# A change to a kernel

A Trainium2 kernel in raw Bass. Each change is traced through the code before it is run; then its result is given, and at the end why.

## The inputs

From the reference program:

~~~python
D_MODEL = 1024
BATCH = 1
SEQ = 256
DEPTH = 2
EPS = 1e-6
MIX_W = 512
N_BRANCH = 4
A_HEADS = 4
A_V_DIM = MIX_W // A_HEADS
A_QK_DIM = A_V_DIM // 2
ATTN_Q_BLOCK = 128
B_HEADS = 4
B_HEAD_DIM = MIX_W // B_HEADS
MOBA_BLOCK = 256
MOBA_TOPK = 3
MOBA_Q_CHUNK = 16
C_WIDTH = MIX_W
C_GROUPS = 8
C_GROUP_DIM = C_WIDTH // C_GROUPS
C_CONV = 4
LRU_C = 8.0
D_HEADS = 4
D_HEAD_DIM = MIX_W // D_HEADS
D_CONV = 4
DELTA_CHUNK = 64
IN_SIZES = (MIX_W, MIX_W, MIX_W,
            MIX_W, MIX_W, MIX_W,
            C_WIDTH, C_WIDTH,
            MIX_W, MIX_W, MIX_W, MIX_W,
            D_HEADS, D_HEADS)
IN_COLS = sum(IN_SIZES)
FFN_DENSE = 2816
N_EXPERTS = 8
TOP_K = 2
FFN_EXPERT = 3584
N_DENSE = (DEPTH + 1) // 2
N_MOE = DEPTH // 2
kernel_name = "hybrid_gated_parallel_mixers_moe"
~~~

The reference program's inputs, by name, type and shape:

~~~text
x: float32 [1, 256, 1024]
norm_mix: float32 [2, 1024]
norm_ffn: float32 [2, 1024]
norm_final: float32 [1024]
w_in: float32 [2, 1024, 6152]
lam_q1: float32 [2, 64]
lam_k1: float32 [2, 64]
lam_q2: float32 [2, 64]
lam_k2: float32 [2, 64]
a_subln: float32 [2, 128]
c_conv_w: float32 [2, 4, 512]
c_conv_b: float32 [2, 512]
c_w_a: float32 [2, 8, 64, 64]
c_b_a: float32 [2, 8, 64]
c_w_x: float32 [2, 8, 64, 64]
c_b_x: float32 [2, 8, 64]
c_lambda: float32 [2, 512]
d_conv_w: float32 [2, 4, 1536]
d_A_log: float32 [2, 4]
d_dt_bias: float32 [2, 4]
d_norm: float32 [2, 128]
w_gate: float32 [2, 1024, 4, 1024]
b_gate: float32 [2, 4, 1024]
w_branch: float32 [2, 4, 512, 1024]
w_out: float32 [2, 1024, 1024]
ffn_w1: float32 [1, 1024, 2816]
ffn_w3: float32 [1, 1024, 2816]
ffn_w2: float32 [1, 2816, 1024]
router: float32 [1, 1024, 8]
moe_w1: float32 [1, 8, 1024, 3584]
moe_w3: float32 [1, 8, 1024, 3584]
moe_w2: float32 [1, 8, 3584, 1024]
~~~

## The kernel

This version passes the check below. Parts that the changes do not touch are left out, as marked.

~~~python
import math
from contextlib import ExitStack
import concourse.bass as bass
from concourse import mybir
F32 = mybir.dt.float32
F32R = mybir.dt.float32r
I32 = mybir.dt.int32
ALU = mybir.AluOpType
ACT = mybir.ActivationFunctionType
AX = mybir.AxisListType.X
P = 128
LAYERS, SEQ, DM = 2, 256, 1024
# ... lines 13 to 21 left out
MIX_SLOTS, FFN_SLOTS = 2, 6
NEG = -1.0e30
LRU_C = 8.0
EXPERTS, TOP_K = 8, 2
# ... lines 26 to 29 left out
PASSES = EXPERTS + OVERFLOWS
# ... lines 31 to 52 left out
class Order:
    def __init__(self, eng, own):
        self.eng, self.own, self.count, self.open = eng, own, {}, []
    def run(self, ins, sem=None):
        sem = self.own if sem is None else sem
        ins.then_inc(sem, 1)
        self.count[sem.name] = self.count.get(sem.name, 0) + 1
        if sem not in self.open:
            self.open.append(sem)
    def settle(self):
        for sem in self.open:
            self.eng.wait_ge(sem, self.count[sem.name])
# ... lines 65 to 68 left out
def mixer_schedule():
# ... lines 70 to 82 left out
    def put(half, *steps):
        for i, step in enumerate(steps):
# ... lines 85 to 119 left out
def product3(pe, out, operands, n, hi_ready=None, lo_ready=None, count=None, lo_at=None):
    if lo_at is None:
        lo_at = count
    for i, (a, b) in enumerate(((0, 0), (0, 1), (1, 0))):
        for k in range(n):
            if k % (n // 2) == 0 and b == 0 and count is not None:
                pe.wait_ge(lo_ready if a else hi_ready, (lo_at if a else count) + k // (n // 2))
# ... lines 127 to 129 left out
def hybrid_trunk(nc, x, consts, params, cdiag, mix_units, dense_units, moe_units, norm_final, out):
    with ExitStack() as ctx:
# ... lines 132 to 215 left out
        at = [0]
        def cols(n):
            at[0] += n
            return small[:, at[0] - n:at[0]]
# ... lines 220 to 228 left out
        assert at[0] <= 512
# ... lines 230 to 240 left out
        names = """in_loaded small_loaded act_own dve_own pool_own
# ... lines 242 to 255 left out
            loads_over w1_hi w1_lo w3_hi w3_lo w2_hi w2_lo xsel_ready xsel_hi_ready xsel_lo_ready
            rt_psum rt_arg rt_exp rt_member rank_psum table_ready
            sel_ready gather_psum gather_ready selT_psum selT_ready y_ready scat_psum scat_taken out_stored"""
        S = {}
        for name in names.split():
            S[name] = sem(name)
        slot_loaded = [sem(f"slot_loaded{i}") for i in range(FFN_SLOTS)]
        def clear_semaphores():
            nums = sorted(s.num for s in sem_list)
            assert nums == list(range(nums[0], nums[-1] + 1))
            with nc.Block() as block:
                @block.sync
                def _(sp):
                    sp.sem_clear(range(nums[0], nums[-1] + 1))
        with nc.Block() as block:
            @block.sync
            def _(sp):
                sp.dma_start(con[:, :], consts).then_inc(S["in_loaded"], 16)
                sp.dma_start(h[:, :, :], x.rearrange("(t p) d -> p t d", p=P)).then_inc(S["in_loaded"], 16)
                sp.wait_ge(S["in_loaded"], 32)
# ... lines 276 to 308 left out
        def norm_split_act(act, o):
            for t in range(TT):
                for q in range(2):
                    act.wait_ge(S["xraw_ready"], 2 * t + q + 1)
                    cut = (slice(None), slice(4 * q, 4 * q + 4), slice(t * P, (t + 1) * P))
                    o.run(act.activation(x_hi[cut], xraw[cut], ACT.Copy), S["x_hi_ready"])
        def norm_split_dve(dve, o):
            for t in range(TT):
                for q in range(2):
                    dve.wait_ge(S["x_hi_ready"], 2 * t + q + 1)
                    dve.wait_ge(S["xraw_ready"], 2 * t + q + 1)
                    cut = (slice(None), slice(4 * q, 4 * q + 4), slice(t * P, (t + 1) * P))
                    o.run(dve.tensor_tensor(x_lo[cut], xraw[cut], x_hi[cut].bitcast(F32), ALU.subtract),
                          S["x_lo_ready"])
        def softplus_dve(dve, o, n, sem_arg, sem_exp, count):
# ... lines 324 to 326 left out
            dve.wait_ge(sem_exp, count)
# ... lines 328 to 344 left out
        def mixer_block(layer):
            with nc.Block() as block:
                @block.sync
                def _(sp):
                    sp.dma_start(par[:, :], params[bass.ds(layer, 1), :, :].rearrange("l p c -> p (l c)")
                                 ).then_inc(S["small_loaded"], 16)
                    sp.dma_start(cdg[:, :, :], cdiag[bass.ds(layer, 1), :, :].rearrange("l p c -> p (l c)")
                                 .rearrange("p (g c) -> p g c", g=8)).then_inc(S["small_loaded"], 16)
                    for u in range(MIX_UNITS):
                        for f in range(2):
                            if u >= MIX_SLOTS:
                                sp.wait_ge(lo_sem(u - MIX_SLOTS), lo_count(2 * (u - MIX_SLOTS) + f))
                            cut = (slice(None), slice(f * UNIT // 2, (f + 1) * UNIT // 2))
                            sp.dma_start(raw[u % MIX_SLOTS][cut],
                                         mix_units[bass.ds(layer, 1), u, :, cut[1]].rearrange("l p c -> p (l c)")
                                         ).then_inc(slot_loaded[u % MIX_SLOTS * 2 + f], 16)
                @block.tensor
                def _(pe):
# ... lines 363 to 513 left out
                    def at_s(i):
                        if i < 4 * HEADS:
# ... lines 516 to 525 left out
                            if b == 0:
                                for c in range(2):
                                    rows = slice(64 * c, 64 * c + 64)
# ... lines 529 to 596 left out
                def _(act):
# ... lines 598 to 600 left out
                    def split_hi(half):
                        u, f = divmod(half, 2)
                        if u < MIX_UNITS:
                            if u >= 2:
                                act.wait_ge(S["unit_done"], u - 1)
                            act.wait_ge(slot_loaded[u % MIX_SLOTS * 2 + f], 16 * (u // MIX_SLOTS + 1))
                            cut = (slice(None), slice(f * UNIT // 2, (f + 1) * UNIT // 2))
# ... lines 608 to 660 left out
                    def c_gates(_):
                        for g, (dst, bias) in enumerate(((c_r, half_ba), (c_i, half_bx))):
# ... lines 663 to 776 left out
                def _(pool):
                    o = Order(pool, S["pool_own"])
                    def split_lo(half):
                        u, f = divmod(half, 2)
                        if u < MIX_UNITS and lo_by_pool(u):
                            pool.wait_ge(S["unit_hi"], half + 1)
                            cut = (slice(None), slice(f * UNIT // 2, (f + 1) * UNIT // 2))
# ... lines 784 to 817 left out
                def _(dve):
                    o = Order(dve, S["dve_own"])
                    TMPD = dtmp
                    def split_lo(half):
                        u, f = divmod(half, 2)
                        if u < MIX_UNITS and not lo_by_pool(u):
                            dve.wait_ge(S["unit_hi"], half + 1)
                            cut = (slice(None), slice(f * UNIT // 2, (f + 1) * UNIT // 2))
# ... lines 826 to 1048 left out
                    def at_oT(b):
# ... lines 1050 to 1061 left out
                        else:
                            o.settle()
                            dve.sem_inc(S["a_out_ready"], 1)
# ... lines 1065 to 1096 left out
                    def acc_lo(q):
                        dve.wait_ge(S["acc_ready"], q + 1)
                        dve.wait_ge(S["acc_hi_ready"], q + 1)
                        pair = (slice(None), slice(2 * q, 2 * q + 2), slice(None))
# ... lines 1101 to 1120 left out
        def over_chunks(eng, n, step):
            with eng.Fori(0, n // 2) as j:
# ... lines 1123 to 1126 left out
        def load_chunk(sp, source, base, base_half):
            def step(c, half, j):
                sp.wait_ge(S["h13_psum"], base + c + 1)
                for i in range(2):
                    sp.dma_start(ffn_raw[3 * half + i], source(3 * c + i)).then_inc(slot_loaded[3 * half + i], 16)
                sp.wait_ge(S["w2_used"], base + c + 1)
                sp.dma_start(ffn_raw[3 * half + 2], source(3 * c + 2)).then_inc(slot_loaded[3 * half + 2], 16)
            return step
        def pe_chunks(pe, n, base, base_half, xT, width, product):
            def up(c, half, j):
                pe.wait_ge(S["f_hT_ready"], base + c + 1)
                for i in range(2):
                    pe.wait_ge(slot_loaded[3 * half + i], (base_half + j + 1) * 16)
# ... lines 1140 to 1146 left out
            def down(c, half, j, first=False, final=False):
                pe.wait_ge(S["f_hT_ready"], base + c + AHEAD + 1)
                pe.wait_ge(slot_loaded[3 * half + 2], (base_half + j + 1) * 16)
# ... lines 1150 to 1153 left out
                last.then_inc(S["w2_used"], 1)
            up(0, 0, 0)
            up(1, 1, 0)
            down(0, 0, 0, first=True)
            with pe.Fori(0, (n - 2) // 2) as j:
                up(2 * j + 2, 0, j + 1)
                down(2 * j + 1, 1, j)
                up(2 * j + 3, 1, j + 1)
                down(2 * j + 2, 0, j + 1)
            if n % 2:
                up(n - 1, 0, n // 2)
                down(n - 2, 1, n // 2 - 1)
                down(n - 1, 0, n // 2, final=True)
            else:
                down(n - 1, 1, n // 2 - 1, final=True)
        def act_chunk(act, base, width):
            def step(c, half, j):
                act.wait_ge(S["h13_psum"], base + c + AHEAD + 1)
                act.wait_ge(S["f_hT_ready"], base + c + 1)
                act.activation(fth[half][:, 0:2 * width], psum[2 * half][:, 0:2 * width], ACT.Tanh,
                               scale=0.5).then_inc(S["f_tanh"], 1)
            return step
        def dve_chunk(dve, base, width):
            def step(c, half, j):
                n = 2 * width
                dve.wait_ge(S["f_tanh"], base + c + 1)
                dve.scalar_tensor_tensor(fs[half][:, 0:n], fth[half][:, 0:n], 1.0, psum[2 * half][:, 0:n],
                                         ALU.add, ALU.mult).then_inc(S["f_h_ready"], 1)
                dve.wait_ge(S["w2_used"], base + c + 1)
                dve.wait_ge(S["f_h_ready"], base + c + 1)
                dve.tensor_tensor(hT[half][:, 0:n], fs[half][:, 0:n], psum[2 * half + 1][:, 0:n],
                                  ALU.mult).then_inc(S["f_hT_ready"], 1)
            return step
        def dense_block():
            with nc.Block() as block:
                @block.sync
                def _(sp):
                    over_chunks(sp, DENSE_CHUNKS, load_chunk(
                        sp, lambda u: dense_units[bass.ds(u, 1), :, :].rearrange("l p c -> p (l c)"), 0, 0))
                    sp.wait_ge(S["w2_used"], DENSE_CHUNKS + AHEAD)
                @block.tensor
                def _(pe):
                    pe.sem_inc(S["h13_psum"], AHEAD)
                    pe.sem_inc(S["w2_used"], AHEAD)
                    norm_pe(pe)
                    pe.wait_ge(S["xraw_ready"], 4)
                    def product(lhsT, w, first, final):
                        for t in range(TT):
                            for n in range(2):
                                last = pe.matmul(psum[4 + 2 * t + n][:, :], lhsT[:, t * P:(t + 1) * P],
                                                 w[:, n * 512:(n + 1) * 512], start=first, stop=final)
                        return last
                    pe_chunks(pe, DENSE_CHUNKS, 0, 0, xraw, SEQ, product)
                @block.scalar
                def _(act):
                    norm_act(act, Order(act, S["act_own"]))
                    over_chunks(act, DENSE_CHUNKS, act_chunk(act, 0, SEQ))
                @block.gpsimd
                def _(pool):
                    norm_pool(pool, Order(pool, S["pool_own"]))
                @block.vector
                def _(dve):
                    o = Order(dve, S["dve_own"])
                    dve.sem_inc(S["f_hT_ready"], AHEAD)
                    norm_dve(dve, o, par_of("norm_ffn"))
                    over_chunks(dve, DENSE_CHUNKS, dve_chunk(dve, 0, SEQ))
                    dve.wait_ge(S["w2_used"], DENSE_CHUNKS + AHEAD)
                    for t in range(TT):
                        for n in range(2):
                            v = h[:, t, n * 512:(n + 1) * 512]
                            o.run(dve.scalar_tensor_tensor(v, psum[4 + 2 * t + n][:, :], 0.5, v, ALU.mult, ALU.add))
                    o.settle()
        def moe_block():
            n = MOE_CHUNKS
            kinds = ("w1", "w3", "w2")
            def half_of(view, f):
                return view[:, f * UNIT // 2:(f + 1) * UNIT // 2]
            with nc.Block() as block:
                @block.sync
                def _(sp):
# ... lines 1234 to 1262 stand in the diff
                    norm_pe(pe)
                    pe.wait_ge(S["xraw_ready"], 4)
                    r = par_of("router").rearrange("p (k e) -> p k e", k=KD)
                    for t in range(TT):
                        for k in range(KD):
                            last = pe.matmul(psum[0][:, 8 * t:8 * t + 8], xraw[:, k, t * P:(t + 1) * P], r[:, k, :],
                                             start=(k == 0), stop=(k == KD - 1))
                    last.then_inc(S["rt_psum"], 1)
                    pe.wait_ge(S["rt_member"], 1)
                    m = member.rearrange("p (t e) -> p t e", t=TT)
                    pe.matmul(psum[1][:, 0:8], trix, m[:, 0, :], start=True, stop=True)
                    pe.matmul(psum[1][:, 8:16], ones, m[:, 0, :], start=True, stop=False)
                    pe.matmul(psum[1][:, 8:16], trix, m[:, 1, :], start=False, stop=True)
                    pe.matmul(psum[1][:, 16:24], ones, m[:, 0, :], start=True, stop=False)
                    pe.matmul(psum[1][:, 16:24], ones, m[:, 1, :], start=False, stop=True).then_inc(S["rank_psum"], 1)
                    pe.wait_ge(S["table_ready"], 1)
                    total = pe.value_load(table_i[0:1, PASSES + 1:PASSES + 2], min_val=EXPERTS, max_val=PASSES)
                    def gather(p):
                        for k in range(KD):
                            for t in range(TT):
                                last = pe.matmul(psum[6 + k // 4][:, (k % 4) * P:(k % 4 + 1) * P],
                                                 xs[:, t, k * P:(k + 1) * P], sel[:, t, :], start=(t == 0),
                                                 stop=(t == TT - 1))
                        last.then_inc(S["gather_psum"], 1)
                    def scatter(t, p):
                        pe.wait_ge(S["y_ready"], p * 2 + 2)
                        pe.wait_ge(S["selT_ready"], p + 1)
                        pe.wait_ge(S["scat_taken"], p * 4 + 2 * t + 2)
                        for m in range(2):
                            last = pe.matmul(psum[6 + m][:, :], selgT[:, t * P:(t + 1) * P],
                                             yexp[:, m * 512:(m + 1) * 512], start=True, stop=True)
                        last.then_inc(S["scat_psum"], 1)
                    def up(i, par_, q):
                        w = [v.rearrange("p (k c) -> p k c", k=KD) for v in w_parts[i]]
                        x = (xsel_hi, xsel_lo)
                        product3(pe, psum[par_ if i == 0 else 2][:, 0:CHUNK],
                                 lambda a, b, k: (x[b][:, k, :], w[a][:, k, :]), KD,
                                 S[kinds[i] + "_hi"], S[kinds[i] + "_lo"], q * 2 + 1
                                 ).then_inc(S[("h1_psum", "h3_psum")[i]], 1)
                    def turn(par_, q):
                        pe.wait_ge(S["f_h_ready"], q + 1)
                        for f in range(2):
                            last = pe.transpose(psum[3][:, f * P:(f + 1) * P], hf[par_][:, f * P:(f + 1) * P],
                                                ident)
                        last.then_inc(S["hT_psum"], 1)
                    def down(par_, q, first=False, final=False):
                        w = [v.rearrange("p (f c) -> p f c", f=2) for v in w_parts[2]]
                        x = (ht_hi[par_], ht_lo[par_])
                        pe.wait_ge(S["f_lo_ready"], q + 1)
                        for i, (a, b) in enumerate(((0, 0), (0, 1), (1, 0))):
                            for f in range(2):
                                if b == 0:
                                    pe.wait_ge(S["w2_lo" if a else "w2_hi"], q * 2 + f + 1)
                                for m in range(2):
                                    last = pe.matmul(psum[4 + m][:, :], x[b][:, f * P:(f + 1) * P],
                                                     w[a][:, f, m * 512:(m + 1) * 512],
                                                     start=first and i == 0 and f == 0, stop=final and i == 2 and f == 1)
                        last.then_inc(S["w2_used"], 1)
                    def step(par_, q):
                        up(0, par_, q)
                        turn(1 - par_, q - 1)
                        up(1, par_, q)
                        down(1 - par_, q - 1)
                    pe.wait_ge(S["sel_ready"], 1)
                    gather(0)
                    with pe.Fori(0, PASSES) as p:
                        with pe.If(p < total):
                            q0 = p * n
                            pe.wait_ge(S["xsel_lo_ready"], p * 2 + 2)
                            up(0, 0, q0)
                            scatter(0, p)
                            up(1, 0, q0)
                            scatter(1, p)
                            up(0, 1, q0 + 1)
                            turn(0, q0)
                            pe.wait_ge(S["scat_taken"], p * 4 + 6)
                            for t in range(TT):
                                last = pe.transpose(psum[6][:, t * P:(t + 1) * P], selg[:, t, :], ident)
                            last.then_inc(S["selT_psum"], 1)
                            up(1, 1, q0 + 1)
                            down(0, q0, first=True)
                            with pe.Fori(0, (n - 2) // 2) as j:
                                for k in range(2):
                                    step(k, q0 + 2 * j + 2 + k)
# ... lines 1347 to 1349 left out
                            turn(1, q0 + n - 1)
                            down(1, q0 + n - 1, final=True)
                        with pe.Else():
                            pe.nop()
                    for t in range(TT):
                        scatter(t, total)
                @block.scalar
                def _(act):
                    norm_act(act, Order(act, S["act_own"]))
                    def split_hi(i, q, slot, loads):
                        act.wait_ge(slot_loaded[2 * i + slot], loads * 16)
                        for f in range(2):
                            act.activation(half_of(w_parts[i][0], f), half_of(ffn_raw[2 * i + slot], f),
                                           ACT.Copy).then_inc(S[kinds[i] + "_hi"], 1)
# ... lines 1364 to 1372 left out
                    total = act.value_load(table_i[0:1, PASSES + 1:PASSES + 2], min_val=EXPERTS, max_val=PASSES)
# ... lines 1374 to 1393 left out
                    with act.Fori(0, PASSES) as p:
                        with act.If(p < total):
                            q0, pairs = p * n, p * (n // 2)
                            step(0, q0, pairs, first=True)
                            step(1, q0 + 1, pairs)
                            act.wait_ge(S["selT_psum"], p + 1)
                            act.activation(selgT, psum[6][:, 0:SEQ], ACT.Copy).then_inc(S["selT_ready"], 1)
                            with act.Fori(0, (n - 2) // 2) as j:
                                for k in range(2):
                                    step(k, q0 + 2 * j + 2 + k, pairs + j + 1)
                            hidden_hi(1, q0 + n - 1)
                            xsel_split(p + 1)
                            act.wait_ge(S["w2_used"], q0 + n + 1)
# ... lines 1407 to 1412 left out
                def _(pool):
                    norm_pool(pool, Order(pool, S["pool_own"]))
                    pool.wait_ge(S["table_ready"], 1)
                    total = pool.value_load(table_i[0:1, PASSES + 1:PASSES + 2], min_val=EXPERTS, max_val=PASSES)
                    with pool.Fori(0, PASSES) as p:
                        with pool.If(p < total):
                            with pool.Fori(0, n // 2) as j:
# ... lines 1420 to 1428 left out
                def _(dve):
                    o = Order(dve, S["dve_own"])
                    dve.sem_inc(S["scat_taken"], 2)
# ... lines 1432 to 1437 left out
                    def each_t(row):
                        return row.unsqueeze(1).to_broadcast([P, TT, EXPERTS])
# ... lines 1440 to 1489 left out
                    total = dve.value_load(table_i[0:1, PASSES + 1:PASSES + 2], min_val=EXPERTS, max_val=PASSES)
                    iota = con[:, C_IOTA:C_IOTA + P]
                    gain = par_of("norm_ffn")
                    def select(p):
                        for t in range(TT):
                            dve.tensor_scalar(sel[:, t, :], iota, so[:, t, bass.ds(p, 1)], None, ALU.is_equal)
                        for t in range(TT):
                            ins = dve.tensor_scalar(selg[:, t, :], iota, so[:, t, bass.ds(p, 1)],
                                                    go[:, t, bass.ds(p, 1)], ALU.is_equal, ALU.mult)
# ... lines 1499 to 1506 left out
                    def xsel_split(p):
                        for m in range(2):
                            dve.wait_ge(S["xsel_hi_ready"], p * 2 + m + 1)
                            cut = (slice(None), slice(4 * m, 4 * m + 4), slice(None))
                            dve.tensor_tensor(xsel_lo[cut], xsel[cut], xsel_hi[cut].bitcast(F32),
                                              ALU.subtract).then_inc(S["xsel_lo_ready"], 1)
                    def split_lo(i, q, slot):
                        for f in range(2):
                            dve.wait_ge(S[kinds[i] + "_hi"], q * 2 + f + 1)
                            dve.tensor_tensor(half_of(w_parts[i][1], f), half_of(ffn_raw[2 * i + slot], f),
                                              half_of(w_parts[i][0], f).bitcast(F32),
                                              ALU.subtract).then_inc(S[kinds[i] + "_lo"], 1)
# ... lines 1519 to 1550 left out
                    with dve.Fori(0, PASSES) as p:
                        with dve.If(p < total):
                            q0 = p * n
                            step(0, q0, first_pass=p)
                            step(1, q0 + 1)
# ... lines 1556 to 1558 left out
                            with dve.Fori(0, (n - 2) // 2) as j:
                                for k in range(2):
                                    step(k, q0 + 2 * j + 2 + k)
                            xsel_gain(p + 1)
                            hidden_lo(1, q0 + n - 1)
# ... lines 1564 to 1566 left out
                    for t in range(TT):
                        scatter_add(t, total)
        with nc.Fori(0, LAYERS) as layer:
# ... lines 1570 to 1576 left out
        with nc.Block() as block:
            gain_row = raw[0][:, 0:DM]
            @block.sync
            def _(sp):
                sp.dma_start(gain_row, norm_final).then_inc(S["in_loaded"], 16)
                for t in range(TT):
                    sp.wait_ge(S["xs_ready"], t + 1)
                    sp.dma_start(out[t * P:(t + 1) * P, :], xs[:, t, :]).then_inc(S["out_stored"], 16)
                sp.wait_ge(S["out_stored"], TT * 16)
# ... lines 1586 to 1649 left out
def kernel(**inputs):
# ... lines 1651 to 1657 left out
    for g, name in enumerate(("c_w_a", "c_w_x")):
        w = v[name].reshape(LAYERS, NB, 2, 64, 64)
        for half in range(2):
            s = slice(64 * half, 64 * half + 64)
# ... lines 1662 to 1677 left out
    aps = {n: nc.dram_tensor(n, a.shape, F32, kind="ExternalInput").ap() for n, a in arrays.items()}
    out = nc.dram_tensor("out", (SEQ, DM), F32, kind="ExternalOutput").ap()
# ... lines 1680 to 1682 left out
~~~

## The check

Each version is built for the chip and then run in the instruction-level simulator with its race detector on. The run must end, and the outputs must be finite and agree with the reference within bounds. A version can fail by a data race, a semaphore race, a deadlock, NaN or inf, wrong values, a read of memory that it has not written, or a refusal by the build. The simulator fills memory that was never written with NaN and refuses most reads of bytes that still belong to an earlier tile.

## Change 1, to the kernel above

~~~diff
--- before.py
+++ after.py
@@ -1234,29 +1234,37 @@
                     def load(row, i, slot):
                         sp.dma_start(ffn_raw[2 * i + slot], moe_units[row, :, :].rearrange("l p c -> p (l c)")
                                      ).then_inc(slot_loaded[2 * i + slot], 16)
-                    def load_chunk_of(expert, c, q, slot):
-                        for i, kind in enumerate(kinds):
-                            sp.wait_ge(S[kind + "_lo"], 2 * q - 2)
-                            load(bass.ds((expert * n + c) * 3 + i, 1), i, slot)
+                    def load_next(expert, c, q, slot, ahead=None):
+                        expert2, c2 = ahead or (expert, c + 2)
+                        for i, e, row, at in ((2, expert, c, q), (0, expert2, c2, q + 2), (1, expert2, c2, q + 2)):
+                            sp.wait_ge(S[kinds[i] + "_lo"], 2 * at - 2)
+                            load(bass.ds((e * n + row) * 3 + i, 1), i, slot)
                     for c in range(2):
                         for i in range(3):
                             load(slice(3 * c + i, 3 * c + i + 1), i, c)
+                    for c in range(2, 4):
+                        for i in range(2):
+                            sp.wait_ge(S[kinds[i] + "_lo"], 2 * c - 2)
+                            load(slice(3 * c + i, 3 * c + i + 1), i, c % 2)
                     sp.wait_ge(S["table_ready"], 1)
                     total = sp.value_load(table_i[0:1, PASSES + 1:PASSES + 2], min_val=EXPERTS, max_val=PASSES)
                     with sp.Fori(0, PASSES) as p:
                         expert = sp.value_load(table_i[0:1, bass.ds(p, 1)], min_val=0, max_val=EXPERTS - 1)
                         after = sp.value_load(table_i[0:1, bass.ds(p + 1, 1)], min_val=0, max_val=EXPERTS - 1)
                         with sp.If(p < total):
-                            with sp.Fori(0, (n - 2) // 2) as j:
+                            with sp.Fori(0, (n - 4) // 2) as j:
                                 for k in range(2):
-                                    load_chunk_of(expert, 2 * j + 2 + k, p * n + 2 * j + 2 + k, k)
+                                    load_next(expert, 2 * j + 2 + k, p * n + 2 * j + 2 + k, k)
                             for k in range(2):
-                                load_chunk_of(after, k, p * n + n + k, k)
+                                load_next(expert, n - 2 + k, p * n + n - 2 + k, k, (after, k))
+                            for k in range(2):
+                                load_next(after, k, p * n + n + k, k)
                         with sp.Else():
                             sp.nop()
-                    for slot in slot_loaded:
-                        sp.wait_ge(slot, total * (n // 2 * 16) + 16)
-                    sp.sem_inc(S["loads_over"], 1)
+                    for i, count in ((0, 2), (1, 2), (2, 1)):
+                        for k in range(2):
+                            sp.wait_ge(slot_loaded[2 * i + k], total * (n // 2 * 16) + count * 16)
+                        sp.sem_inc(S["loads_over"], 1)
                 @block.tensor
                 def _(pe):
                     pe.sem_inc(S["w2_used"], 1)
~~~

### Trace

1. The diff in order, all on the sync queue of `moe_block`.
 - `load_chunk_of` becomes `load_next`: for chunk q it loads w2 of q, then w1 and w3 of q + 2, into `ffn_raw[2 * i + slot]`, each behind a wait on `w2_lo`, `w1_lo` or `w3_lo`.
 - The prologue gains four loads: w1 and w3 of chunks 2 and 3, before the `table_ready` wait.
 - The inner loop goes from (n − 2)//2 to (n − 4)//2 trips. A tail pair passes `(after, k)` as `ahead`, and a last pair runs `load_next(after, k, p * n + n + k, k)`.
 - The closing waits on `slot_loaded` get a count per kind, and `loads_over` is incremented once per kind instead of once.

2. The size of n. `MOE_CHUNKS` is in a left-out line. A chunk is 256 wide (two blocks of P in `turn`), and FFN_EXPERT is 3584, which suggests n = 14. The existing loops over slot pairs and `n // 2` need n even in any case. With n even, p * n is even and chunk q always sits in slot q % 2. Chunk q + 2 therefore shares the slot of q, which is what passing one `slot` for both assumes.

3. Is the reuse wait right? `load_next` waits for `2 * at - 2`. Each chunk adds two to a `_lo` semaphore, one per half; for `w1_lo` and `w3_lo` that is in `split_lo`: `.then_inc(S[kinds[i] + "_lo"], 1)`. Chunk at − 2 has finished both halves when the count is 2(at − 2) + 2 = 2·at − 2. Since `split_lo` first waits for `kinds[i] + "_hi"`, the hi half has read the slot too. No overwrite of live bytes: closed by `sp.wait_ge(S[kinds[i] + "_lo"], 2 * at - 2)`.

4. Could two DMAs share one `slot_loaded` semaphore in flight? The Trainium skill's DMA page warns that two in-flight DMAs on one semaphore can let a wait pass too soon. Here the next load to a slot follows a `_lo` count that itself follows `act.wait_ge(slot_loaded[2 * i + slot], loads * 16)`. Only one is in flight per semaphore.

5. Prologue. For c = 2 the waits are `w1_lo` ≥ 2 and `w3_lo` ≥ 2; for c = 3 both are ≥ 4. They need the splits of chunks 0 and 1, whose loads were all issued just above. The queue now reaches `table_ready` late, but nothing printed makes another engine need sync before chunk 2. Rows 3c + i are expert 0, as before. This does assume that pass 0 uses expert 0, as the old prologue did for chunks 0 and 1; `total` is at least EXPERTS, so every expert has a pass.

6. First pass, p = 0, n = 14. The j loop has 5 trips, covering c = 2 to 11.
 - q = 2: w2 chunk 2 waits `w2_lo` ≥ 2, then w1 chunk 4 waits `w1_lo` ≥ 6 (chunk 2, loaded in the prologue).
 - q = 11: w2 chunk 11 waits 20, w1 chunk 13 waits 24.
 - Tail pair q = 12, 13: w2 chunks 12 and 13, then w1 and w3 of chunks 14 and 15, which are `after` rows 0 and 1, waiting 26 and 28.
 - Last pair q = 14, 15: w2 of `after` rows 0 and 1, then w1 and w3 of chunks 16 and 17, `after` rows 2 and 3 through `(expert, c + 2)`.

 Rows and slots are right. The next pass begins at q = 16 with w2 chunk 16 and w1 chunk 18, so no row is skipped or repeated.

7. Middle-pass progress. Can sync block on w1 while someone needs a w2 it has not issued? At the w1 load for q + 2 it waits for the split of w1 chunk q, and w2 up to q is already issued. PE's `step` runs `down(1 - par_, q - 1)` after `up(0, par_, q)`, so it needs w2 only up to q − 1 at that stage. No cycle there.

8. The last executed pass, p = total − 1. Let T = total · n. The last pair has q = T and T + 1.
 - Tail pair: w1 of chunks T and T + 1 wait `w1_lo` ≥ 2T − 2 and 2T. Both can be met by the T real chunks.
 - Last pair, w2: `w2_lo` ≥ 2T − 2 and 2T. Also met.
 - Last pair, w1 with at = T + 2: `w1_lo` ≥ 2T + 2. With at = T + 3: 2T + 4.

 In the old code the largest wait for any kind was q = T + 1, giving 2T, exactly the number of increments of T chunks.

9. Does anything raise `w1_lo` past 2T? PE waits for `q * 2 + 1` and one more in `product3`, so the count is exact, two per chunk with no head start. The printed DVE loop runs n `step` calls per pass under `dve.If(p < total)`: step(0), step(1), then 2·(n − 2)//2. That gives T chunks. The body of `step` is left out, so a split made one chunk ahead cannot be excluded from it. One ahead would reach only 2T + 2 and still fail 2T + 4.

10. Could a split run two ahead? `w_parts[0]` is one hi/lo pair with no slot index. Splitting chunk T + 1 means overwriting chunk T's parts, and PE never runs `up` for chunk T: its last are `q0 + n - 1`, then `scatter(t, total)`. Nothing printed makes such splits. `w3_lo` faces the same limit.

11. Effect: sync stays in the p = total − 1 pass on `w1_lo` ≥ 2T + 2 (or at the latest 2T + 4). It never reaches the closing waits or `loads_over`, and the block cannot end. This does not depend on timing or data, since total ≥ 8 always reaches a last pass.

12. The closing code, for completeness. w1 and w3 per slot: 2 prologue loads plus 7 per pass, matching `count` 2; w2: 1 plus 7, matching 1. The arithmetic is consistent with loads that would have landed. `loads_over` would now reach 1 after w1's slots alone, so a waiter for 1 would be released before w3 and w2 had landed. No waiter for it is printed, and the point lies behind the hang.

13. Weighing. Reuse, parity, rows and counts hold. The trailing prefetch asks for splits of chunks that no pass consumes, on every schedule. The weaker `loads_over` comes later and is never reached. The forecast is a hang in the first layer's expert block, with sync waiting on `w1_lo`.

Verdict before the run: it deadlocks (chance of passing: 5 in 100).

### Result

The version deadlocked.

~~~text
DeadlockException: Deadlock detected!
simulate(): machine quiescent with 5 timeline(s) still parked — deadlock:
  Core 0: PL waits for SP, SP waits for DVE, DVE waits for PL.
  The program has branches, so an instruction said to be still to come may never run.
  Core 0: PL is stuck at I-8017 (EventSemaphore): barrier_Pool_Activation_PE_DVE_SP_gather (Sem96) is 3 and must be >= 4. SP I-6097 (Drain, just before kernel.py:269) adds 1 on each pass of its loop, and SP is stuck in that loop at I-8251; 23 more instructions would add to it.
  Core 0: SP is stuck at I-8251 (FusedRegOps, just before kernel.py:1235): w1_lo (Sem213) is 226 and must be >= 228. DVE I-7797 (TensorTensor, kernel.py:1524) adds 1 on each pass of its loop, and DVE is stuck in that loop at I-8013; 9 more instructions would add to it.
  Core 0: DVE is stuck at I-8013 (EventSemaphore, just after kernel.py:1535): barrier_Pool_Activation_PE_DVE_SP_release (Sem97) is 0 and must be >= 1. PL I-6101 (EventSemaphore) adds 4 on each pass of its loop, and PL is stuck in that loop at I-8017; 5 more instructions would add to it.
  Core 0: PE is stuck at I-8011 (EventSemaphore, just after kernel.py:1300): barrier_Pool_Activation_PE_DVE_SP_release (Sem97) is 0 and must be >= 1. PL I-6101 (EventSemaphore) adds 4 on each pass of its loop, and PL is stuck in that loop at I-8017; 5 more instructions would add to it.
  ... the rest is left out
~~~

## Trying a fix

Steps 8 to 11 found it. With T = 8 * 14 = 112, `w1_lo` at 226 is 2T + 2, one chunk ahead; SP needs 228, 2T + 4, for chunk T + 3. The last pass must skip this prefetch, which lowers the closing counts.

~~~diff
--- before.py
+++ after.py
@@ -1259,11 +1259,18 @@
                                 load_next(expert, n - 2 + k, p * n + n - 2 + k, k, (after, k))
                             for k in range(2):
-                                load_next(after, k, p * n + n + k, k)
+                                sp.wait_ge(S["w2_lo"], 2 * (p * n + n + k) - 2)
+                                load(bass.ds((after * n + k) * 3 + 2, 1), 2, k)
                         with sp.Else():
                             sp.nop()
-                    for i, count in ((0, 2), (1, 2), (2, 1)):
-                        for k in range(2):
-                            sp.wait_ge(slot_loaded[2 * i + k], total * (n // 2 * 16) + count * 16)
-                        sp.sem_inc(S["loads_over"], 1)
+                        with sp.If(p + 1 < total):
+                            for k in range(2):
+                                for i in range(2):
+                                    sp.wait_ge(S[kinds[i] + "_lo"], 2 * (p * n + n + k + 2) - 2)
+                                    load(bass.ds((after * n + k + 2) * 3 + i, 1), i, k)
+                        with sp.Else():
+                            sp.nop()
+                    for slot in slot_loaded:
+                        sp.wait_ge(slot, total * (n // 2 * 16) + 16)
+                    sp.sem_inc(S["loads_over"], 1)
                 @block.tensor
                 def _(pe):
~~~

The largest last-pass wait becomes 2T, which T chunks supply. Each w1 or w3 slot gets 2 + 7 * total - 1 loads, each w2 slot 1 + 7 * total, so one closing count fits all. `loads_over` again follows every load. Both w2 loads now precede the guarded ones, with no new dependence. The second `If` and a race hidden by the hang are the risks, both judged modest. Chance of passing: 85 in 100.

The patched version passed the check.

The run confirms the cure under the simulator, not on a chip. It proves neither the guard nor the single `loads_over` alone. The patch gives up the staged increments, though no waiter for them is printed and no run showed them at fault.

"no new dependence" is not exact. In a pass before the last, with E = (p + 1) * n, the w1 load of chunk E + 2 now stands behind the w2 wait for chunk E + 1. That is harmless, since the split of w2 chunk E − 1, which pass p consumes, meets it. n = 14 and total = 8 are inferred, since `MOE_CHUNKS` and the table are not printed; with n = 14, the 228 in the message fits only p = 7 and k = 1.

## Why change 1 failed

A wait must be reachable by the increments that the program still makes. The Trainium skill's page on hangs names unsatisfiable semaphore waits as a cause, so a chip would hang too (not run). Before the change, each kind's last wait was for the split of a chunk that the last pass consumes. Nothing was loaded behind the split of a chunk past the end.

The trace in hindsight. Steps 8 to 11 decided it.

Step 9's "That gives T chunks" is false for the w1 and w3 splits: DVE split one chunk more than the passes consume. `w1_lo` stood at 2T + 2, and SP had passed the `w3_lo` wait for that same count before it hung. Its fallback, that 2T + 2 would "still fail 2T + 4", is what happened. Of step 11's two alternatives, the wait for 2T + 2 passed and the wait for 2T + 4 hung.

Step 13's "first layer's" is a guess; the message names no layer. The sizes speak against it: `N_DENSE = (DEPTH + 1) // 2` and `N_MOE = DEPTH // 2` give one dense and one expert block, which suggests that the first layer is the dense one. Steps 2, 9 and 10 leaned on left-out lines.

Neither run shown here tests step 12's fear about the staged `loads_over`: the deadlock came before it, and the patched version has one increment after all six slots.

To carry over. When a prefetch is pushed further ahead, compute its reuse wait in the last executed pass and compare it with the most the consumer's semaphore can ever reach, counting the consumer's own look-ahead.
